# A change to a kernel

A Trainium2 kernel in raw Bass for eight cores. Each change is traced through the code before it is run; then its result is given, and at the end why.

## The inputs

From the reference program:

~~~python
D_MODEL = 2048
BATCH = 1
SEQ = 512
DEPTH = 1
D_MIX = D_MODEL
D_ATTN = D_MIX // 2
D_CONV = D_MIX - D_ATTN
ATTN_HEAD_DIM = 64
ATTN_VALUE_DIM = 2 * ATTN_HEAD_DIM
N_ATTN_HEADS = D_ATTN // ATTN_VALUE_DIM
QK_COLS = N_ATTN_HEADS * 2 * ATTN_HEAD_DIM
V_COLS = N_ATTN_HEADS * ATTN_VALUE_DIM
GLU_COLS = 2 * D_CONV
D_IN_PROJ = 2 * QK_COLS + V_COLS + GLU_COLS
CONV_WIDTH = 31
QUERY_BLOCK = 128
REL_BUCKETS = 32
REL_MAX_EXACT = REL_BUCKETS // 2
REL_MAX_DISTANCE = 128
PEER_HEADS = 8
PEER_N_KEYS = 128
PEER_N_EXPERTS = PEER_N_KEYS * PEER_N_KEYS
PEER_KEY_DIM = 256
PEER_HALF_DIM = PEER_KEY_DIM // 2
PEER_TOPK = 16
PEER_TOKEN_BLOCK = 128
LN_EPS = 1e-5
DEEPNORM_ALPHA = (2.0 * DEPTH) ** 0.25
DEEPNORM_BETA = (8.0 * DEPTH) ** -0.25
kernel_name = "hybrid_diffattn_conformer_peer_deepnorm"
_drawn_inputs = setup_inputs
def setup_inputs(seed: int = 0) -> dict:
    key = jax.random.key(seed)
    ks = jax.random.split(key, 24)
    f32 = jnp.float32
    nrm = lambda k, shape: jax.random.normal(k, shape, f32)
    L = DEPTH
    return {
        "x": nrm(ks[0], (BATCH, SEQ, D_MODEL)),
        "w_in": nrm(ks[1], (L, D_MODEL, D_IN_PROJ)) * D_MODEL ** -0.5,
        "b_glu": 0.02 * nrm(ks[2], (L, GLU_COLS)),
        "conv_w": nrm(ks[3], (L, CONV_WIDTH, D_CONV)) * CONV_WIDTH ** -0.5,
        "conv_b": 0.02 * nrm(ks[4], (L, D_CONV)),
        "conv_ln_g": 1.0 + 0.02 * nrm(ks[5], (L, D_CONV)),
        "conv_ln_b": 0.02 * nrm(ks[6], (L, D_CONV)),
        "lambda_q1": 0.1 * nrm(ks[7], (L, ATTN_HEAD_DIM)),
        "lambda_k1": 0.1 * nrm(ks[8], (L, ATTN_HEAD_DIM)),
        "lambda_q2": 0.1 * nrm(ks[9], (L, ATTN_HEAD_DIM)),
        "lambda_k2": 0.1 * nrm(ks[10], (L, ATTN_HEAD_DIM)),
        "subln_g": 1.0 + 0.02 * nrm(ks[11], (L, ATTN_VALUE_DIM)),
        "rel_bias": 0.1 * nrm(ks[12], (REL_BUCKETS, N_ATTN_HEADS)),
        "w_out": nrm(ks[13], (L, D_MIX, D_MODEL)) * (D_MIX ** -0.5) * DEEPNORM_BETA,
        "ln1_g": 1.0 + 0.02 * nrm(ks[14], (L, D_MODEL)),
        "ln1_b": 0.02 * nrm(ks[15], (L, D_MODEL)),
        "peer_wq": nrm(ks[16], (L, D_MODEL, PEER_HEADS * PEER_KEY_DIM)) * D_MODEL ** -0.5,
        "peer_keys": nrm(ks[17], (L, PEER_HEADS, 2, PEER_N_KEYS, PEER_HALF_DIM)) * PEER_HALF_DIM ** -0.5,
        "peer_u": nrm(ks[18], (L, PEER_N_EXPERTS, D_MODEL)) * D_MODEL ** -0.5,
        "peer_v": nrm(ks[19], (L, PEER_N_EXPERTS, D_MODEL)) * DEEPNORM_BETA,
        "ln2_g": 1.0 + 0.02 * nrm(ks[20], (L, D_MODEL)),
        "ln2_b": 0.02 * nrm(ks[21], (L, D_MODEL)),
    }
def setup_inputs(seed=0):
    import zlib
    import numpy as np
    out = dict(_drawn_inputs(seed))
    spreads = {}
    factors = {'b_glu': 2.91,
     'conv_ln_g': 2.832,
     'conv_ln_b': 3.117,
     'lambda_q2': 3.453,
     'lambda_k2': 5.172,
     'ln2_g': 8.247,
     'ln2_b': 7.945,
     'lambda_q1': 3.561,
     'lambda_k1': 4.627,
     'subln_g': 2.932}
    for name, (base, spread) in spreads.items():
        noise = np.random.default_rng([zlib.crc32(name.encode()), seed]).standard_normal(out[name].shape)
        drawn = base * np.exp(spread * noise) if base else spread * noise
        out[name] = __import__('jax').numpy.asarray(drawn.astype(out[name].dtype))
    for name, factor in factors.items():
        out[name] = (out[name] * factor).astype(out[name].dtype)
    return out
~~~

## The kernel

This version passes the check below. Parts that the changes do not touch are left out, as marked.

~~~python
import math
from contextlib import ExitStack
import numpy as np
import concourse.bass as bass
from concourse import mybir
from concourse.alu_op_type import AluOpType as ALU
F32 = mybir.dt.float32
F32R = mybir.dt.float32r
U32 = mybir.dt.uint32
ACT = mybir.ActivationFunctionType
AX_X = mybir.AxisListType.X
CORES = 8
P = 128
T = 512
OWN = T // CORES
D = 2048
KT = D // P
CB = 512
HEADS = 8
DH = 64
DC = 1024
CT = DC // P
TAPS = 31
HALO = TAPS - 1
CONV_T = HALO + OWN
CH_PAR = TAPS + 5
BUCKETS = 32
MAX_EXACT = BUCKETS // 2
MAX_DISTANCE = 128
PH = 8
NK = 128
TOPK = 16
EPS = 1e-5
ALPHA = 2.0 ** 0.25
LAMBDA_INIT = 0.8 - 0.6 * math.exp(-0.3 * 0)
MASKED = -1.0e30
TAKEN = -3.0e38
QK_COLS = HEADS * 2 * DH
V_COL0 = 2 * QK_COLS
GLU_COL0 = V_COL0 + HEADS * 2 * DH
BV = OWN - 1 + T
HALF = D // 2
LAST_CUTS = (0, CB, CB + CB // 2, HALF)
LK, UK = 4, 2
RAW_SLOTS = 6
HI_SLOTS = 6
KEY_SLOTS = 4
SLOT_BYTES = LK * 512 * 4
LATE_KEY_SLOTS = 2
ROOMS = RAW_SLOTS + KEY_SLOTS + 7 + LATE_KEY_SLOTS
BLOCK_UNITS = KT // UK
LOADS = ("KGGGGG" * 2 + "KGG" + "GQ" * 4 + "K" + "QQKQQKKK" + "O" * 5 + "XOXVVXVVXVVVVOO" + "A" * 8 + "W" * 16)
UNITS = len(LOADS) * LK // UK
def query_tile(r):
    return (0, 8, 4, 12)[r // 2] + r % 2 * UK
def value_part(n):
    return n // 2 % 2, n // 4 * 2 + n % 2
def at(kind, n):
    return 2 * [l for l, k in enumerate(LOADS) if k == kind][n // 2] + n % 2
def unit(u):
    return LOADS[u // 2], 2 * LOADS[:u // 2].count(LOADS[u // 2]) + u % 2
U_WQ = at("W", 0)
WIDE = [u for u in range(UNITS) if unit(u)[0] in "GKX"]
def wide_before(u):
    return sum(w < u for w in WIDE)
PRODUCTS = ((0, 0), (0, 1), (1, 0))
K_BANKS = (0, 1, 2, 3)
GLU_BANKS = (4, 5, 4, 5)
GLU_T_BANKS = (6, 7)
Q_BANKS = (4, 5)
QT_BANKS = (6, 4)
CONV_BANK, LOGIT_BANK, TURN_BANK = 4, 6, 7
PX_BANKS = (0, 1)
PX_KEPT = 8
PV_BANK = 7
AT_BANK = 6
ACC = (5, 4, 3, 2)
X1_BANKS = (6, 7, 0, 1)
LN_BANK = 7
QP_BANKS = (0, 1)
SC_BANKS = (6, 7)
TAIL = 96
REST = T - TAIL
STAGED = 2 * UK
PARTS = ((4, 16), (4, 8), (8, 12), (12, 16))
LAST_REST = ("G", 20)
TAIL_AT = ("G", 0)
REST_AT = {("K", 2): 1, ("K", 4): 2, ("K", 6): 3}
FIRST_SLOT, STAGE_SLOTS = 1, (0, 2)
SLOTS = 4 * TOPK
GB_ROWS = 16
GB1_BANKS = ((0, 1), (2, 3))
GB2_BANKS = ((3, 2), (0, 1))
GB2_AT = 24
SPREADS = 8
ROUTE_AFTER = {1: 8, 2: 14, 3: 22}
GATES_LATER = 3
FIRST_ROWS = 4
FIRST_LATE = U_WQ + 12
def bucket_ranges():
    out = [[] for _ in range(BUCKETS)]
    for n in range(T):
        b = n
        if n >= MAX_EXACT:
            b = MAX_EXACT + int(math.log(n / MAX_EXACT) / math.log(MAX_DISTANCE / MAX_EXACT) * (BUCKETS - MAX_EXACT))
            b = min(b, BUCKETS - 1)
        out[b].append(n)
    return [(o[0], o[-1]) if o else None for o in out]
def follow(kind, n):
    v = at(kind, n)
    w = wide_before(v) + HI_SLOTS
    return WIDE[w] if w < len(WIDE) else max(v, WIDE[-1])
FREE_AT = ([-1, -3, -1] + [-2] * (RAW_SLOTS - 3) + [at("K", 12 + n // 2) for n in range(KEY_SLOTS)]
           + [at("O", 0)] + [at("O", 3)] * 3 + [at("O", 7)] + [at("K", 14)] * LATE_KEY_SLOTS + [at("X", 7)] * 2)
def load_slots():
    free = list(FREE_AT)
    slots = []
    for l in range(UNITS // 2):
        slots.append(min(range(ROOMS), key=lambda s: free[s]))
        free[slots[-1]] = 2 * l + 1
    before = [max((k for k in range(l) if slots[k] == slots[l]), default=None) for l in range(len(slots))]
    return slots, before
def window_parts(u, tail, rest):
    if unit(u) == TAIL_AT:
        tail(0)
    if unit(u) in REST_AT:
        rest(REST_AT[unit(u)])
class Steps:
    def __init__(self, eng, sem):
        self.eng, self.sem, self.total = eng, sem, 0
    def __call__(self, ins):
        self.total += 1
        return ins.then_inc(self.sem, 1)
    def wait(self, behind=0):
        if self.total > behind:
            self.eng.wait_ge(self.sem, self.total - behind)
def layer(nc, first_rows, x_tailT, x_restT, x_loads, x_own, par, lam_rows, weights, rel_bias_t,
          gb_rows, keys_t, peer_u, peer_v, out):
    bias_rows = nc.dram_tensor("bias_rows", [HEADS, BV], F32, kind="Internal")
    BASE, END = 16512, 229344
    top = [BASE]
    def place(name, shape, dt, at=None):
        size = (int(np.prod(shape[1:])) * 4 + 31) // 32 * 32
        if at is None:
            at = top[0]
            top[0] += size
        assert at + size <= END, (name, at + size - END)
        return nc.alloc_sbuf_tensor_at(name, shape, dt, offset=at), at, at + size
    def fixed(name, shape, dt):
        return place(name, shape, dt)[0]
    actT, ACTT = place("actT", [P, KT, 2, T], F32R)[:2]
    RAW = place("rows", [P, RAW_SLOTS, LK, CB], F32)[1]
# ... lines 153 to 160 left out
    PR_END = top[0]
    x_tail, X_TAIL, MOMENTS_END = place("x_tail", [P, KT, TAIL], F32)
    MOMENTS = X_TAIL + KT * OWN * 4
# ... lines 164 to 201 left out
    PX = ACTT + (KEY_SLOTS + LATE_KEY_SLOTS) * SLOT_BYTES
# ... lines 203 to 254 left out
    def stage_x(kt):
        n = kt // UK
        col = ((n + n + kt % UK) * CB) if n else kt * CB
        return stages[n][:, col:col + CB]
    def stage_w(n):
        return stages[n][:, (1 - n) * UK * CB:(2 - n) * UK * CB].rearrange("p (j c) -> p j c", j=UK)
    def row_buffer(s):
        return raw[s][:, :, :].rearrange("p j c -> p (j c)")
    ctx = ExitStack()
    with ctx:
        psum = ctx.enter_context(nc.psum_tensor("psum", [P, 8, CB], F32))
        def sem(name):
            return ctx.enter_context(nc.semaphore(name))
# ... lines 268 to 299 left out
        ln_in, ln_stat, ln_halves, ln_step = sem("ln_in"), sem("ln_stat"), sem("ln_halves"), sem("ln_step")
# ... lines 301 to 311 left out
        PARAMS = 3 * 16
        def wait_low(eng, u):
            eng.wait_ge(unit_lo, wide_before(u) + 1)
# ... lines 315 to 322 left out
        def unit_rows(u, slots):
            l, k0 = u * UK // LK, u * UK % LK
            return slots[slot_of[l]][:, k0:k0 + UK, :]
        def unit_raw(u):
            return unit_rows(u, raw)
        def unit_low(u):
            return unit_rows(u, raw_low)
        block = ctx.enter_context(nc.Block())
        @block.sync
        def _(sp):
            def source(l):
                if LOADS[l] == "X":
                    return x_loads[LOADS[:l].count("X")]
                return weights[l - LOADS[:l].count("X")]
            def load(l):
                s = slot_of[l]
# ... lines 339 to 350 left out
            def load_tail(i):
                k0, k1 = PARTS[i]
                sp.dma_start(x_tail[:, k0:k1, :], x_tailT[:, k0:k1, :]).then_inc(tail_in, 16)
            def load_rest(i):
                k0, k1 = PARTS[i]
                sp.dma_start(x_rest[:, k0:k1, :], x_restT[:, k0:k1, :]).then_inc(rest_in[i], 16)
            def load_window(u):
                window_parts(u, load_tail, lambda i: None if i == len(PARTS) - 1 else load_rest(i))
                if unit(u) == LAST_REST:
                    load_rest(len(PARTS) - 1)
# ... lines 361 to 382 left out
            def mask_bias(h):
                pool.wait_ge(bias_in[h % 2], 16 * (h // 2 + 1))
                b = bias_t[0:OWN, h % 2, :]
                nc.gpsimd.tensor_tensor(bias_t[OWN:P, h % 2, :], b, pad_s[0:OWN, :], ALU.add).then_inc(bias_ok, 1)
                pool.wait_ge(bias_ok, 2 * h + 1)
                nc.gpsimd.tensor_tensor(b, b, pad_s[0:OWN, :], ALU.add).then_inc(bias_ok, 1)
            def pick_rows():
                pool.wait_ge(unit_used, at("X", 5) + 1)
                pool.wait_ge(consts, 7)
                nc.gpsimd.tensor_copy(row_pick[:, :, :], ident[0:GB_ROWS, 0:GB_ROWS].unsqueeze(2).broadcast_to([GB_ROWS, GB_ROWS, OWN])).then_inc(pick_ok, 1)
            def last_columns():
                pool.wait_ge(gb2_ok, 4)
                pool.wait_ge(y_z, 1)
                cols = slice(LAST_CUTS[2], HALF)
                nc.gpsimd.tensor_tensor(y[:, cols], y[:, cols], gb2[:, 0, cols], ALU.mult).then_inc(y_zg, 1)
                pool.wait_ge(y_zg, 1)
                nc.gpsimd.tensor_tensor(y[:, cols], y[:, cols], gb2[:, 1, cols], ALU.add).then_inc(y_pool, 1)
            def gather(table, slots, arrived, j):
                s = j % len(slots)
                if j < len(slots):
                    pool.wait_ge(unit_used, 2 * max(l for l in range(UNITS // 2) if slot_of[l] == slots[s]) + 2)
                nc.gpsimd.indirect_dma_start(row_buffer(slots[s]), None, table[0],
                                             bass.IndirectOffsetOnAxis(idx[:, j:j + 1], 0)).then_inc(arrived[s], 16)
            def gather_u(j):
                if j % TOPK == 0 and j or j == 1:
                    pool.wait_ge(idx_ok, j // TOPK + 1)
                if j >= len(u_slots):
                    pool.wait_ge(dot_ok, j - len(u_slots) + 1)
                gather(peer_u, u_slots, u_in, j)
            def gather_v(j):
                if j >= len(v_slots):
                    pool.wait_ge(v_used, j - len(v_slots) + 1)
                gather(peer_v, v_slots, v_in, j)
            def stage_own_rows(n):
                pool.wait_ge(stage_in[n], 16)
                for kt in range(n * UK, (n + 1) * UK):
                    last = nc.gpsimd.tensor_copy(x_tail[:, kt, TAIL - OWN:TAIL], stage_x(kt)[:, T - OWN:T])
                last.then_inc(stage_own, 1)
# ... lines 421 to 442 left out
        def _(act):
            def stage_high(kts):
                for kt in kts:
                    nc.scalar.activation(actT[:, kt, 0, :], stage_x(kt), ACT.Copy).then_inc(stage_hi, 1)
# ... lines 447 to 465 left out
            def tail_high(i):
                act.wait_ge(tail_in, 16)
                kts = slice(*PARTS[i])
                nc.scalar.activation(actT[:, kts, 0, REST:T], x_tail[:, kts, :], ACT.Copy).then_inc(tail_hi, 1)
            def rest_high(i):
                act.wait_ge(rest_in[i], 16)
                kts = slice(*PARTS[i])
                nc.scalar.activation(actT[:, kts, 0, 0:REST], x_rest[:, kts, :], ACT.Copy).then_inc(rest_hi, 1)
            def keep_keys(n, heads):
                act.wait_ge(unit_used, at("K", n) + 1)
                for h in heads:
                    nc.scalar.activation(kT[:, h, :], psum[:, K_BANKS[h % 4], :], ACT.Copy).then_inc(kT_ok, 1)
            def keep_glu(i, part):
                act.wait_ge(unit_used, at("G", (2 * i + part + 1) * BLOCK_UNITS - 1) + 1)
                if i:
                    act.wait_ge(glu_t, part + 1)
                nc.scalar.activation(glu_raw[:, part, :], psum[0:CONV_T, GLU_BANKS[2 * i + part], :], ACT.Copy).then_inc(glu_out, 1)
            def gate_sigmoid(i):
                act.wait_ge(glu_t, 2 * i + 1)
                act.wait_ge(par_in, PARAMS)
# ... lines 486 to 490 left out
            def keep_queries(b):
                act.wait_ge(unit_used, at("Q", b * BLOCK_UNITS + BLOCK_UNITS - 1) + 1)
                if b:
                    act.wait_ge(q_t, 1)
                nc.scalar.activation(qs[:, :], psum[:, Q_BANKS[b], :], ACT.Copy, scale=DH ** -0.5).then_inc(qs_ok, 1)
            def conv_mean():
                act.wait_ge(cl_sum, 1)
                nc.scalar.activation(conv_mu[:, :], psum[:, CONV_BANK, 0:OWN], ACT.Copy, scale=1.0 / DC).then_inc(cl_mu, 1)
            def conv_squares():
                act.wait_ge(cl_sub, 1)
                nc.scalar.activation(conv_sq[:, :, :], conv_y[:, :, :], ACT.Square).then_inc(cl_sq, 1)
            def conv_deviation():
                act.wait_ge(cl_sum, 2)
                nc.scalar.activation(conv_std[:, :], psum[:, CONV_BANK, 0:OWN], ACT.Sqrt, scale=1.0 / DC, bias=EPS).then_inc(cl_std, 1)
            def conv_swish():
                act.wait_ge(cl_mul, 1)
                for ct in range(CT):
                    nc.scalar.activation(mixT[:, CT + ct, :], conv_y[:, ct, :], ACT.Silu, scale=chan[:, ct, TAPS + 1:TAPS + 2],
                                         bias=chan[:, ct, TAPS + 2:TAPS + 3]).then_inc(mix_conv, 1)
            def load_bias(h):
                act.dma_start(bias_t[0:OWN, h % 2, :], bass.AP(bias_rows, h * BV, [[1, OWN], [1, T]])).then_inc(bias_in[h % 2], 16)
            def store_bias():
                act.wait_ge(bv_built, 1)
                act.dma_start(bias_rows.ap(), bv[:, :]).then_inc(bias_out, 16)
            def first_biases():
                act.wait_ge(bias_out, 16)
                load_bias(0)
                load_bias(1)
            def exps(h):
                act.wait_ge(at_max, h + 1)
                nc.scalar.activation(ex[:, h % 2, :], ex[:, h % 2, :], ACT.Exp, bias=neg_max[:, h:h + 1],
                                     accum_out=esum[:, h:h + 1]).then_inc(at_exp, 1)
                if h + 2 < HEADS:
                    load_bias(h + 2)
            def keep_map(h):
                act.wait_ge(p_ps, h + 1)
                nc.scalar.activation(pT_hi[:, :, h * OWN:(h + 1) * OWN], psum[:, TURN_BANK, 0:4 * OWN].rearrange("p (k t) -> p k t", k=4),
                                     ACT.Copy).then_inc(p_hi, 1)
            def keep_px(n):
                b, c = divmod(n, 4)
                if c < 3:
                    act.wait_ge(px_ps, 3 * b + c + 1)
                else:
                    act.wait_ge(unit_used, at("X", 2 * b + 1) + 1)
                if n >= PX_KEPT:
                    act.wait_ge(unit_used, at("V", 4 * (b - 2) + 3) + 1)
                nc.scalar.activation(pxT[:, n % PX_KEPT, :], psum[:, PX_BANKS[n % len(PX_BANKS)], :], ACT.Copy).then_inc(px_ok, 1)
            def head_squares():
                nc.scalar.activation(ms[:, 0:1], rsum[:, 0:1], ACT.Sqrt).then_inc(ms_ok, 1)
                act.wait_ge(ms_ok, 1)
                act.wait_ge(unit_used, at("V", KT - 1) + 1)
                for i in range(HEADS // 2):
                    nc.scalar.activation(sq_junk[:, i, :], psum[:, PV_BANK, i * P:(i + 1) * P], ACT.Square,
                                         accum_out=ms[:, i:i + 1]).then_inc(ms_ok, 1)
                act.wait_ge(ms_ok, HEADS // 2 + 1)
                nc.scalar.activation(ms[:, :], ms[:, :], ACT.Sqrt, scale=1.0 / P, bias=EPS).then_inc(ms_std, 1)
            def keep_attn():
                act.wait_ge(attn_t, 1)
                nc.scalar.activation(mixT[:, 0:HEADS, :], psum[:, AT_BANK, :].rearrange("p (k t) -> p k t", k=HEADS),
                                     ACT.Copy, scale=sub_g).then_inc(mix_attn, 1)
            def load_residual():
                act.wait_ge(unit_used, at("X", 3) + 1)
                act.dma_start(x1[:, HALF:D], x_own).then_inc(own_in, 16)
            def load_norm_rows():
                act.wait_ge(unit_used, at("X", 5) + 1)
                act.dma_start(gb_rows_s[:, :], gb_rows).then_inc(gb_in, 16)
            def keep_last_norm():
                act.wait_ge(gb2_ps, 4)
                for part in range(2):
                    for b in range(2):
                        nc.scalar.activation(gb2[:, part, b * CB:(b + 1) * CB], psum[:, GB2_BANKS[part][b], :], ACT.Copy).then_inc(gb2_ok, 1)
            def load_sub_keys():
                act.wait_ge(unit_used, at("V", KT - 1) + 1)
                act.dma_start(keysT[:, :, :], keys_t).then_inc(keys_in, 16)
            def first_deviation():
                act.wait_ge(ln_square, 1)
                nc.scalar.activation(ln_rstd[:, :], ln_var[:, :], ACT.Sqrt, bias=EPS).then_inc(ln_std, 1)
            def last_norm():
                act.wait_ge(y_var, 1)
                nc.scalar.activation(y_own[2][:, :], y_own[1][:, :], ACT.Sqrt, bias=EPS).then_inc(y_std, 1)
                act.wait_ge(y_shift, 1)
                act.wait_ge(gelu_ok, SLOTS)
                cols = slice(LAST_CUTS[2], HALF)
                nc.scalar.activation(y[:, cols], psum[:, ACC[1], LAST_CUTS[2] - CB:HALF - CB], ACT.Identity,
                                     scale=y_own[2][:, :], bias=y_own[3][:, :]).then_inc(y_z, 1)
            def keep_x1T(b):
                act.wait_ge(x1_t, b + 1)
                both = x1T[:, :, :].rearrange("p (h b k) t -> p b k h t", h=2, b=2)
                nc.scalar.activation(both[:, b, :, :, :], psum[:, X1_BANKS[b], :].rearrange("p (k h t) -> p k h t", k=4, h=2),
                                     ACT.Copy).then_inc(x1T_ok, 1)
            def x1_copy():
                act.wait_ge(ln_y, 2)
                act.wait_ge(x1_t, 2)
                nc.scalar.activation(x1[OWN:P, HALF:D], x1[OWN:P, 0:HALF], ACT.Copy).then_inc(x1_twin, 1)
                nc.scalar.activation(x1[0:OWN, HALF:D], x1[OWN:P, 0:HALF], ACT.Copy).then_inc(x1_twin, 1)
                act.wait_ge(x1_twin, 2)
                nc.scalar.activation(x1[OWN:P, 0:HALF], x1[0:OWN, 0:HALF], ACT.Copy).then_inc(x1_twin, 1)
            def keep_queries2(g):
                act.wait_ge(unit_used, U_WQ + (g + 1) * BLOCK_UNITS)
                nc.scalar.activation(qs2[:, g % 2, :], psum[:, ACC[g], :], ACT.Copy).then_inc(qs2_ok, 1)
            def gate_exp(g):
                act.wait_ge(diff_ok, g + 1)
                a = gate[:, g * TOPK:(g + 1) * TOPK]
                nc.scalar.activation(a, a, ACT.Exp).then_inc(g_exp, 1)
            def load_parameters():
                for dst, src in ((rel_t[:, :], rel_bias_t), (lam_in[:, :, :], lam_rows), (pars[:, :], par)):
                    act.dma_start(dst, src).then_inc(par_in, 16)
            def lambda_exp():
                act.wait_ge(lam_step, 2)
                nc.scalar.activation(lam_s[:, :], lam_s[:, :], ACT.Exp).then_inc(lam_exp, 1)
            after = {u: [] for u in range(UNITS)}
            def then(kind, n, task, *args):
                after[at(kind, n)].append(lambda: task(*args))
            def when_used(kind, n, task, *args):
                after[follow(kind, n)].append(lambda: task(*args))
            then("G", 1, load_parameters)
            then("G", 10, store_bias)
            then("G", 11, lambda_exp)
            when_used("G", 7, keep_glu, 0, 0)
            when_used("K", 2, gate_sigmoid, 0)
            when_used("K", 3, first_biases)
            when_used("G", 15, keep_glu, 0, 1)
            then("G", 27, keep_glu, 1, 0)
            then("K", 6, gate_sigmoid, 1)
            then("K", 7, keep_glu, 1, 1)
            then("K", 7, keep_queries, 0)
            then("K", 7, keep_keys, 7, range(0, 4))
            then("K", 13, exps, 0)
            then("K", 14, exps, 1)
            then("K", 15, keep_queries, 1)
            then("K", 15, keep_map, 0)
            then("K", 15, exps, 2)
            then("K", 15, keep_map, 1)
            then("K", 15, keep_keys, 11, range(4, 6))
            then("K", 15, exps, 3)
            then("K", 15, keep_map, 2)
            then("K", 15, exps, 4)
            then("K", 15, keep_map, 3)
            then("K", 15, conv_mean)
            then("K", 15, exps, 5)
            then("K", 15, conv_squares)
            then("X", 1, keep_map, 4)
            then("X", 1, conv_deviation)
            then("X", 1, conv_swish)
            then("X", 1, keep_map, 5)
            then("X", 1, exps, 6)
            then("X", 1, exps, 7)
            then("X", 1, keep_map, 6)
            then("X", 1, keep_map, 7)
            for n in range(KT):
                then("X", min(n // 4 * 2 + 3, 7), keep_px, n)
                if n == 7:
                    then("X", 7, load_residual)
                if n == 11:
                    then("X", 7, load_norm_rows)
            then("V", 15, head_squares)
            then("V", 15, load_sub_keys)
            then("O", 15, keep_attn)
            then("W", 5, first_deviation)
            for b in range(2):
                then("W", 5, keep_x1T, b)
            for g in range(3):
                then("W", (9, 21, 29)[g], keep_queries2, g)
            then("W", 10, x1_copy)
            then("W", 12, gate_exp, 0)
            for u in range(UNITS):
                window_parts(u, tail_high, rest_high)
                if u in WIDE:
                    high(u)
                for task in after.get(u, ()):
                    task()
            keep_queries2(3)
            for j in range(SLOTS):
                act.wait_ge(dot_ok, j + 1)
                nc.scalar.activation(gelu[:, j:j + 1], dots[:, j:j + 1], ACT.Gelu).then_inc(gelu_ok, 1)
                if j == GB2_AT:
                    keep_last_norm()
                for g, dots_before in ROUTE_AFTER.items():
                    if j == dots_before:
                        gate_exp(g)
            nc.scalar.activation(ms[:, 1:2], ms[:, 0:1], ACT.Sqrt)
            last_norm()
            store_half(act, 1)
        @block.tensor
        def _(pe):
            def parts(u):
                return hi[:, wide_before(u) % HI_SLOTS, :, :], unit_low(u)
            def key_unit(u, r):
                w = parts(u)
                for kk in range(UK):
                    kt = r * UK + kk
                    if kt < STAGED:
                        pe.wait_ge(stage_lo, kt + 1)
                    elif kk == 0 and ("K", r) in REST_AT:
                        pe.wait_ge(rest_lo, REST_AT["K", r])
                        pe.wait_ge(tail_lo, 1)
                    if u == 0 and kk:
                        wait_low(pe, 0)
                    for c in range(4):
                        for n, (wi, ai) in enumerate(PRODUCTS):
                            last = nc.tensor.matmul(psum[:, K_BANKS[c], :], w[wi][:, kk, c * P:(c + 1) * P], actT[:, kt, ai, :],
# ... lines 692 to 750 left out
            def value_unit(u, b, r):
                w = unit_raw(u)
                l = u * UK // LK
                if b == 0 and r == 0:
                    pe.wait_ge(alpha_ok, 1)
                    for half in range(2):
                        nc.tensor.matmul(psum[half * OWN:(half + 1) * OWN, PV_BANK, :], alpha_id[:, OWN:P], pad_s[0:OWN, :],
                                         start=True, stop=False)
                pe.wait_ge(raw_in[slot_of[l]], 16 * slot_of[:l + 1].count(slot_of[l]))
                for kk in range(UK):
# ... lines 761 to 763 left out
                    for c in range(4):
                        h = 4 * b + c
                        last = nc.tensor.matmul(psum[c % 2 * OWN:(c % 2 + 1) * OWN, PV_BANK, h // 2 * P:(h // 2 + 1) * P],
                                                pxT[:, kt % PX_KEPT, h * OWN:(h + 1) * OWN], w[:, kk, c * P:(c + 1) * P],
                                                start=False, stop=(kt == KT - 1 and h >= HEADS - 2))
# ... lines 769 to 782 left out
            def wq_unit(u, i, r):
                if i == 0:
                    pe.wait_ge(x1T_ok, r // 4 + 1)
                own_unit(u, query_tile(r), ACC[i], lambda kt: x1T[:, kt, :], r == 0, r == BLOCK_UNITS - 1)
            def glu_transposes(i, part):
                pe.wait_ge(glu_out, 2 * i + part + 1)
                if part:
# ... lines 790 to 794 left out
            def turn_queries(b):
                pe.wait_ge(qs_ok, b + 1)
                pe.wait_ge(conv_in_ok, 1)
                for h in range(4):
                    last = nc.tensor.transpose(psum[:, QT_BANKS[b], h * P:(h + 1) * P], qs[:, h * P:(h + 1) * P], ident[:, :])
                last.then_inc(q_t, 1)
            def conv_sums(n):
                pe.wait_ge(cl_tiles, n + 1)
                pe.wait_ge(qblk_ok, 2)
                nc.tensor.matmul(psum[:, CONV_BANK, 0:OWN], ones[:, :], conv_s[:, n, :], start=True, stop=True).then_inc(cl_sum, 1)
            def logits(h):
                if h % 4 == 0:
                    pe.wait_ge(qblk_ok, h // 4 + 1)
                if h:
                    pe.wait_ge(at_add, h)
                if h < 6:
                    pe.wait_ge(kT_ok, h + 1)
                else:
                    pe.wait_ge(kT_late, h - 5)
                nc.tensor.matmul(psum[:, LOGIT_BANK, :], qblk[:, h, :], kT[:, h, :], start=True, stop=True).then_inc(logit_ok, 1)
            def turn_maps(h):
                pe.wait_ge(map_w, h + 1)
                if h:
                    pe.wait_ge(p_lo, h)
                else:
                    pe.wait_ge(conv_in_ok, 2)
                for k in range(T // P):
                    last = nc.tensor.matmul(psum[:, TURN_BANK, k * OWN:(k + 1) * OWN], ex[:, h % 2, k * P:(k + 1) * P], jmat[:, h % 2, :],
                                            start=True, stop=True)
                last.then_inc(p_ps, 1)
            def attn_transposes():
                for i in range(HEADS // 2):
                    pe.wait_ge(attn_ok, i // 2 + 1)
                    last = nc.tensor.transpose(psum[:, AT_BANK, i * P:(i + 1) * P], attn[:, i * P:(i + 1) * P], ident[:, :])
                last.then_inc(attn_t, 1)
            def keep_clock(n, bank):
                for _ in range(n):
                    nc.tensor.matmul(psum[:, bank, 0:P], ones[:, :], ones[:, :], start=True, stop=True)
            def norm_rows(row, bank):
                for h in range(2):
                    last = nc.tensor.matmul(psum[h * OWN:(h + 1) * OWN, bank, :], row_pick[:, row + h, :], gb_rows_s[:, :], start=True, stop=True)
                return last
            def first_norm_rows(part):
                pe.wait_ge(gb_in, 16)
                pe.wait_ge(pick_ok, 1)
                for b in range(2):
                    norm_rows(4 * part + 2 * b, GB1_BANKS[part][b]).then_inc(gb1_ok, 1)
            def last_norm_rows():
                for part in range(2):
                    for b in range(2):
                        norm_rows(8 + 4 * part + 2 * b, GB2_BANKS[part][b]).then_inc(gb2_ps, 1)
            def join_first():
                pe.wait_ge(half_ok, 1)
                pe.wait_ge(ln_mvs, 1)
                for h in range(2):
                    last = nc.tensor.matmul(psum[h * OWN:(h + 1) * OWN, LN_BANK, 0:2], half_sum, ln_mv[:, :], start=True, stop=True)
                last.then_inc(ln_halves, 1)
            def x1_transposes(b):
                pe.wait_ge(ln_y, b + 1)
                for k in range(4):
                    last = nc.tensor.transpose(psum[:, X1_BANKS[b], k * P:(k + 1) * P],
                                               x1[:, (4 * b + k) * P:(4 * b + k + 1) * P], ident[:, :])
                last.then_inc(x1_t, 1)
            def scores(g):
                pe.wait_ge(qs2_ok, g + 1)
                for r in range(4):
                    last = nc.tensor.transpose(psum[:, QP_BANKS[g % 2], r * P:(r + 1) * P], qs2[:, g % 2, r * P:(r + 1) * P], ident[:, :])
                last.then_inc(qp_ps, 1)
                pe.wait_ge(qp_ok, g + 1)
                pe.wait_ge(keys_in, 16)
                if g == 2:
                    pe.wait_ge(idx_ok, 1)
                for r in range(4):
                    half, sub = divmod(r, 2)
                    head = half * PH // 2 + g
                    last = nc.tensor.matmul(psum[half * OWN:(half + 1) * OWN, SC_BANKS[g % 2], (g // 2 * 2 + sub) * NK:(g // 2 * 2 + sub + 1) * NK],
                                            qpT[:, g % 2, r, :], keysT[:, 2 * head + sub, :], start=True, stop=True)
                last.then_inc(sc_ps, 1)
            after = {u: [] for u in range(UNITS)}
            def then(kind, n, task, *args):
                after[at(kind, n)].append(lambda: task(*args))
            then("K", 2, glu_transposes, 0, 0)
            then("G", 19, glu_transposes, 0, 1)
            then("G", 27, glu_transposes, 1, 0)
            then("K", 6, glu_transposes, 1, 1)
            then("K", 7, turn_queries, 0)
            then("K", 8, logits, 0)
            then("K", 9, logits, 1)
            then("K", 10, turn_queries, 1)
            then("K", 10, turn_maps, 0)
            then("K", 10, logits, 2)
            then("K", 11, turn_maps, 1)
            then("K", 11, logits, 3)
            then("K", 12, turn_maps, 2)
            then("K", 12, logits, 4)
            then("K", 13, turn_maps, 3)
            then("K", 13, logits, 5)
            then("K", 13, conv_sums, 0)
            then("K", 14, turn_maps, 4)
            then("K", 14, conv_sums, 1)
            then("K", 15, turn_maps, 5)
            then("K", 15, logits, 6)
            then("O", 2, logits, 7)
            then("O", 5, turn_maps, 6)
            then("O", 7, turn_maps, 7)
            then("O", 15, attn_transposes)
            then("A", 15, first_norm_rows, 0)
            then("A", 15, join_first)
            then("A", 15, first_norm_rows, 1)
            then("A", 15, x1_transposes, 0)
            then("A", 15, keep_clock, 2, PV_BANK)
            then("W", 1, x1_transposes, 1)
            then("W", 7, scores, 0)
            then("W", 20, scores, 1)
            then("W", 28, scores, 2)
            pe.wait_ge(consts, 2)
            keep_clock(20, GLU_BANKS[0])
            pe.wait_ge(consts, 7)
            for u in range(UNITS):
                if u == 0:
                    pe.wait_ge(first_lo, 1)
                elif u in WIDE:
                    wait_low(pe, u)
                kind, n = unit(u)
                if kind == "G":
                    glu_unit(u, n // BLOCK_UNITS, n % BLOCK_UNITS)
                elif kind == "K" and n < BLOCK_UNITS:
                    key_unit(u, n)
                elif kind == "K":
                    key_pair_unit(u, (n - BLOCK_UNITS) // 4, n % 4)
                elif kind == "Q":
                    query_unit(u, n // BLOCK_UNITS, n % BLOCK_UNITS)
                elif kind == "X":
                    map_unit(u, n // 2, n)
                elif kind == "V":
                    value_unit(u, *value_part(n))
                elif kind == "W":
                    wq_unit(u, n // BLOCK_UNITS, n % BLOCK_UNITS)
                else:
                    rows_unit(u, "OA".index(kind), n // CT, n % CT)
                for task in after[u]:
                    task()
            scores(3)
            def add_rows(j):
                pe.wait_ge(spread_ok, j + 1)
                pe.wait_ge(v_in[j % len(v_slots)], 16 * (j // len(v_slots) + 1))
                for b in range(2):
                    for h in range(2):
                        last = nc.tensor.matmul(psum[h * OWN:(h + 1) * OWN, ACC[b], :], spread[:, j % SPREADS, :],
                                                row_buffer(v_slots[j % len(v_slots)])[:, (2 * h + b) * CB:(2 * h + b + 1) * CB],
                                                start=False, stop=j == SLOTS - 1)
                    if j == SLOTS - 1:
                        last.then_inc(sum_ok, 1)
                if j < SLOTS - 1:
                    last.then_inc(v_used, 1)
            def join_halves():
                pe.wait_ge(half_ok, 1)
                pe.wait_ge(y_moments, 1)
                for h in range(2):
                    last = nc.tensor.matmul(psum[h * OWN:(h + 1) * OWN, SC_BANKS[0], 0:2], half_sum, y_mv[:, :], start=True, stop=True)
                last.then_inc(y_halves, 1)
            pe.wait_ge(qs2_ok, 4)
            last_norm_rows()
            pe.wait_ge(x1_twin, 3)
            for b in range(2):
                for h in range(2):
                    nc.tensor.matmul(psum[h * OWN:(h + 1) * OWN, ACC[b], :], alpha_id[:, 0:OWN],
                                     x1[0:OWN, (2 * h + b) * CB:(2 * h + b + 1) * CB], start=True, stop=False)
            for j in range(SLOTS):
                add_rows(j)
                if j == SLOTS - 3:
                    keep_clock(10, QP_BANKS[0])
            join_halves()
        @block.vector
        def _(dve):
            def stage_low(kts):
                for kt in kts:
                    dve.wait_ge(stage_hi, kt + 1)
                    nc.vector.tensor_tensor(actT[:, kt, 1, :], stage_x(kt), actT[:, kt, 0, :].bitcast(F32), ALU.subtract).then_inc(stage_lo, 1)
            def low(u):
                if u == 0:
                    stage_low([0])
                    dve.wait_ge(first_hi, 1)
                    nc.vector.tensor_tensor(unit_low(0)[:, 0, :], stage_w(0)[:, 0, :], hi[:, 0, 0, :].bitcast(F32),
                                            ALU.subtract).then_inc(first_lo, 1)
                    stage_low([1])
                    dve.wait_ge(unit_hi, 1)
                    nc.vector.tensor_tensor(unit_low(0)[:, 1, :], stage_w(0)[:, 1, :], hi[:, 0, 1, :].bitcast(F32),
                                            ALU.subtract).then_inc(unit_lo, 1)
                    return
# ... lines 985 to 992 left out
            def tail_low(i):
                dve.wait_ge(tail_hi, i + 1)
                kts = slice(*PARTS[i])
                nc.vector.tensor_tensor(actT[:, kts, 1, REST:T], x_tail[:, kts, :], actT[:, kts, 0, REST:T].bitcast(F32),
                                        ALU.subtract).then_inc(tail_lo, 1)
            def rest_low(i):
                dve.wait_ge(rest_hi, i)
                kts = slice(*PARTS[i])
                nc.vector.tensor_tensor(actT[:, kts, 1, 0:REST], x_rest[:, kts, :], actT[:, kts, 0, 0:REST].bitcast(F32),
                                        ALU.subtract).then_inc(rest_lo, 1)
# ... lines 1003 to 1012 left out
            def lambda_sums():
                nc.vector.tensor_tensor(lam_pr[:, :, :], lam_in[:, 0:4:2, :], lam_in[:, 1:4:2, :], ALU.mult).then_inc(lam_step, 1)
                dve.wait_ge(lam_step, 1)
                nc.vector.reduce_sum(lam_s[:, :], lam_pr[:, :, :], AX_X).then_inc(lam_step, 1)
                nc.vector.tensor_scalar(sub_g, sub_g, 1.0 - LAMBDA_INIT, None, ALU.mult).then_inc(lam_step, 1)
# ... lines 1018 to 1036 left out
            conv = Steps(dve, conv_step)
            def conv_taps(i, t0, t1):
                half = slice(4 * i, 4 * i + 4)
                dve.wait_ge(conv_in_ok, i + 1)
                def of_channel(n):
                    return chan[:, half, n:n + 1].broadcast_to([P, 4, OWN])
                def products(tap):
                    return conv_pr[tap % 3][:, :, :]
                def multiply(tap):
                    conv.wait(1)
                    conv(nc.vector.tensor_tensor(products(tap), conv_in[:, half, tap:tap + OWN], of_channel(tap), ALU.mult))
# ... lines 1048 to 1065 left out
            def over_channels(t):
                return t[:, :].unsqueeze(1).broadcast_to([P, CT, OWN])
            def sum_tiles(src):
                return nc.vector.reduce_sum(conv_s[:, 0 if src is conv_y else 1, :], src[:, :, :].rearrange("p c t -> p t c"), AX_X)
            def conv_sum():
                conv.wait()
                sum_tiles(conv_y).then_inc(cl_tiles, 1)
            def conv_square_sum():
                dve.wait_ge(cl_sq, 1)
                sum_tiles(conv_sq).then_inc(cl_tiles, 1)
            def conv_centre():
                dve.wait_ge(cl_mu, 1)
                nc.vector.tensor_tensor(conv_y[:, :, :], conv_y[:, :, :], over_channels(conv_mu), ALU.subtract).then_inc(cl_sub, 1)
            def conv_scale():
                dve.wait_ge(cl_std, 1)
                nc.vector.reciprocal(conv_std[:, :], conv_std[:, :]).then_inc(cl_rstd, 1)
                dve.wait_ge(cl_rstd, 1)
                nc.vector.tensor_tensor(conv_y[:, :, :], conv_y[:, :, :], over_channels(conv_std), ALU.mult).then_inc(cl_mul, 1)
# ... lines 1084 to 1099 left out
            def map_low(h):
                dve.wait_ge(p_hi, h + 1)
                heads = slice(h * OWN, (h + 1) * OWN)
                nc.vector.tensor_tensor(pT_lo[:, :, heads], psum[:, TURN_BANK, 0:4 * OWN].rearrange("p (k t) -> p k t", k=4),
                                        pT_hi[:, :, heads].bitcast(F32), ALU.subtract).then_inc(p_lo, 1)
            def keep_late_keys():
                dve.wait_ge(unit_used, at("K", 15) + 1)
                for h in (6, 7):
                    nc.vector.tensor_copy(kT[:, h, :], psum[:, K_BANKS[h % 4], :]).then_inc(kT_late, 1)
            def head_norm():
# ... lines 1110 to 1113 left out
                for i in (0, 2):
                    nc.vector.tensor_tensor(a3[:, i:i + 2, :], psum[:, PV_BANK, i * P:(i + 2) * P].rearrange("p (h c) -> p h c", c=P),
                                            ms[:, i:i + 2].unsqueeze(2).broadcast_to([P, 2, P]), ALU.mult).then_inc(attn_ok, 1)
            def halves_factor():
                dve.wait_ge(p_ps, HEADS)
                nc.vector.tensor_scalar(half_sum, pair_sum[:, :], 0.5, None, ALU.mult).then_inc(half_ok, 1)
# ... lines 1120 to 1165 left out
            def join_queries2(g):
                dve.wait_ge(qp_ps, g + 1)
                both = psum[:, QP_BANKS[g % 2], :].rearrange("p (r n t) -> p r t n", r=4, n=2)
                nc.vector.reduce_sum(qpT[:, g % 2, :, :], both, AX_X).then_inc(qp_ok, 1)
            def first_expert():
                route(nc.vector.tensor_copy(top_f[:, :, 0:1], top_i[:, :, 0:1]))
                route.wait()
                route(nc.vector.scalar_tensor_tensor(name_f[:, 0:1], top_f[:, 0, 0:1], float(NK), top_f[:, 1, 0:1], ALU.mult, ALU.add))
                route.wait()
                nc.vector.tensor_copy(idx[:, 0:1], name_f[:, 0:1]).then_inc(idx_first, 1)
            def route_head(g):
                dve.wait_ge(sc_ps, 1 if g == 0 else PH // 2)
                route.wait()
                found = psum[:, SC_BANKS[g % 2], g // 2 * 2 * NK:(g // 2 + 1) * 2 * NK].rearrange("p (r n) -> p r n", r=2)
                top16(found, sc2, top_v, top_i, 2, first_expert if g == 0 else None)
                route.wait()
                first = bass.AP(top_v, 0, [[2 * TOPK, P], [1, TOPK], [0, TOPK]])
                second = bass.AP(top_v, TOPK, [[2 * TOPK, P], [0, TOPK], [1, TOPK]])
                route(nc.vector.tensor_tensor(cand[:, 0, :].rearrange("p (a b) -> p a b", a=TOPK), first, second, ALU.add))
                route(nc.vector.tensor_copy(top_f[:, :, :], top_i[:, :, :]))
                route.wait()
                top16(cand, cand2, best_v, best_c, 1)
                route.wait()
                route(nc.vector.tensor_scalar(pick_u[:, 0, :], best_c[:, 0, :], 4, None, ALU.logical_shift_right))
                route(nc.vector.tensor_scalar(pick_u[:, 1, :], best_c[:, 0, :], 15, None, ALU.bitwise_and))
                route.wait()
                route(nc.vector.tensor_copy(pick_f[:, :, :], pick_u[:, :, :]))
                route.wait()
                one = [t[:, 0, :].rearrange("p (k a) -> p k a", k=TOPK) for t in (cand, cand2)]
                for half in range(2):
                    rank = bass.AP(pick_f, half * TOPK, [[2 * TOPK, P], [1, TOPK], [0, TOPK]])
                    places = bass.AP(iota_top, 0, [[TOPK, P], [0, TOPK], [1, TOPK]])
                    route(nc.vector.tensor_tensor(one[half], rank, places, ALU.is_equal))
                for half in range(2):
                    names = bass.AP(top_f, half * TOPK, [[2 * TOPK, P], [0, TOPK], [1, TOPK]])
                    route.wait(1)
                    route(nc.vector.tensor_tensor(one[half], one[half], names, ALU.mult))
                for half in range(2):
                    route.wait(1)
                    route(nc.vector.reduce_sum(ij[:, half, :], one[half], AX_X))
                route.wait()
                route(nc.vector.scalar_tensor_tensor(name_f[:, :], ij[:, 0, :], float(NK), ij[:, 1, :], ALU.mult, ALU.add))
                route.wait()
                s = slice(g * TOPK, (g + 1) * TOPK)
                known = 1 if g == 0 else 0
                nc.vector.tensor_copy(idx[:, g * TOPK + known:(g + 1) * TOPK], name_f[:, known:]).then_inc(idx_ok, 1)
                nc.vector.tensor_tensor(gate[:, s], best_v[:, 0, :], bass.AP(best_v, 0, [[TOPK, P], [0, TOPK]]),
                                        ALU.subtract).then_inc(diff_ok, 1)
            def gates(g):
                e = gate[:, g * TOPK:(g + 1) * TOPK]
                dve.wait_ge(g_exp, g + 1)
                route(nc.vector.reduce_sum(gsum[:, 0:1], e, AX_X))
                route.wait()
                route(nc.vector.reciprocal(gsum[:, 1:2], gsum[:, 0:1]))
                route.wait()
                nc.vector.tensor_scalar(e, e, gsum[:, 1:2], None, ALU.mult).then_inc(gate_ok, 1)
            def dot(j):
                s = j % len(u_slots)
                dve.wait_ge(u_in[s], 16 * (j // len(u_slots) + 1))
                row = row_buffer(u_slots[s])
                nc.vector.scalar_tensor_tensor(row, row, 1.0, x1[:, :], ALU.mult, ALU.mult, accum_out=dots[:, j:j + 1]).then_inc(dot_ok, 1)
            def spread_weight(j):
                dve.wait_ge(gelu_ok, j + 1)
                dve.wait_ge(gate_ok, j // TOPK + 1)
                if j >= SPREADS:
                    dve.wait_ge(v_used, j - SPREADS + 1)
                nc.vector.tensor_scalar(spread[:, j % SPREADS, :], pair_sum[:, :], gelu[:, j:j + 1], gate[:, j:j + 1],
                                        ALU.mult, ALU.mult).then_inc(spread_ok, 1)
            after = {u: [] for u in range(UNITS)}
            def then(kind, n, task, *args):
                after[at(kind, n)].append(lambda: task(*args))
            def when_used(kind, n, task, *args):
                after[follow(kind, n)].append(lambda: task(*args))
            then("G", 6, bias_by_distance)
            then("G", 7, lambda_sums)
            then("G", 13, map_signs)
            then("G", 23, glu_value, 0)
            then("G", 25, conv_taps, 0, 0, 4)
            then("G", 27, conv_taps, 0, 4, 8)
            then("G", 29, conv_taps, 0, 8, 12)
            then("G", 31, conv_taps, 0, 12, 14)
            then("K", 7, conv_taps, 0, 14, 29)
            then("K", 7, glu_value, 1)
            then("K", 7, query_blocks, 0)
            then("K", 9, conv_taps, 0, 29, 31)
            then("K", 9, conv_taps, 1, 0, 5)
            then("K", 11, softmax_start, 0)
            then("K", 11, conv_taps, 1, 5, 11)
            then("K", 11, map_weights, 0)
            then("K", 11, softmax_start, 1)
            then("K", 11, conv_taps, 1, 11, 18)
            then("K", 13, query_blocks, 1)
            then("K", 13, map_weights, 1)
            then("K", 13, map_low, 0)
            then("K", 13, softmax_start, 2)
            then("K", 13, conv_taps, 1, 18, 23)
            then("K", 13, map_weights, 2)
            then("K", 13, map_low, 1)
            then("K", 13, softmax_start, 3)
            then("K", 15, conv_taps, 1, 23, 27)
            then("K", 15, map_weights, 3)
            then("K", 15, map_low, 2)
            then("K", 15, softmax_start, 4)
            then("K", 15, conv_taps, 1, 27, 31)
            then("K", 15, conv_sum)
            then("K", 15, map_weights, 4)
            then("K", 15, map_low, 3)
            then("K", 15, softmax_start, 5)
            then("K", 15, conv_centre)
            then("K", 15, map_weights, 5)
            then("K", 15, conv_square_sum)
            then("X", 1, map_low, 4)
            then("X", 1, conv_scale)
            then("X", 1, keep_late_keys)
            then("X", 1, map_low, 5)
            then("X", 1, softmax_start, 6)
            then("X", 1, softmax_start, 7)
            then("X", 1, map_weights, 6)
            then("X", 1, map_weights, 7)
            then("X", 1, map_low, 6)
            then("X", 1, map_low, 7)
            then("X", 1, halves_factor)
            then("V", 15, head_norm)
            for b in range(2):
                then("A", CT * b + CT - 1, add_mix, b)
            then("W", 2, first_norm)
            then("W", 7, join_queries2, 0)
            then("W", 11, route_head, 0)
            for u in range(FIRST_LATE):
                window_parts(u, tail_low, rest_low)
                if u in WIDE:
                    low(u)
                for task in after[u]:
                    task()
            j = 0
            for u in range(FIRST_LATE, UNITS):
                if u == FIRST_LATE:
                    gates(0)
                    dve.wait_ge(x1_twin, 3)
                if u in (U_WQ + 21, U_WQ + 29):
                    join_queries2((u - U_WQ) // 8 - 1)
                if u % 4 == 3:
                    dot(j)
                    j += 1
            join_queries2(3)
            done = 0
            while j < SLOTS:
                dot(j)
                j += 1
                while done < j:
                    spread_weight(done)
                    done += 1
                for g, dots_before in ROUTE_AFTER.items():
                    if j == dots_before:
                        route_head(g)
                    if j == dots_before + GATES_LATER:
                        gates(g)
            last = Steps(dve, y_step)
            for b in range(2):
                dve.wait_ge(sum_ok, b + 1)
                nc.vector.bn_stats(y_stats[:, b, :], psum[:, ACC[b], :]).then_inc(y_stat, 1)
            dve.wait_ge(y_stat, 2)
            nc.vector.bn_aggr(y_mv[:, :], y_stats[:, :, :].rearrange("p a s -> p (a s)")).then_inc(y_moments, 1)
            dve.wait_ge(y_moments, 1)
            dve.wait_ge(y_halves, 1)
            mean, var = psum[:, SC_BANKS[0], 0:1], psum[:, SC_BANKS[0], 1:2]
            last(nc.vector.tensor_tensor(y_own[0][:, :], y_mv[:, 0:1], mean, ALU.subtract))
            last.wait()
# ... lines 1334 to 1348 left out
def in_slot_order(rows):
    return rows.reshape(-1, P, rows.shape[1]).transpose(1, 0, 2).reshape(P, LK * CB)
def weight_loads(w_in, w_out, wq):
    loads = []
    for l, kind in enumerate(LOADS):
        n = 2 * LOADS[:l].count(kind)
        b, r = divmod(n, BLOCK_UNITS)
        w, col = w_in, 0
# ... lines 1357 to 1370 left out
            tiles = [w_out[(kt + (CT if kind == "O" else 0)) * P:][:P, h * HALF + b * CB:][:, :CB] for kt in (r, r + 1) for h in range(2)]
# ... lines 1372 to 1378 left out
def kernel(x, w_in, b_glu, conv_w, conv_b, conv_ln_g, conv_ln_b, lambda_q1, lambda_k1, lambda_q2, lambda_k2, subln_g,
# ... lines 1380 to 1414 left out
    args = {n: nc.dram_tensor(n, a.shape, F32, kind="ExternalInput").ap() for n, a in in_maps[0].items()}
    out = nc.dram_tensor("out", (OWN, D), F32, kind="ExternalOutput").ap()
# ... lines 1417 to 1420 left out
~~~

## The check

Each version is built for the chip and then run in the instruction-level simulator with its race detector on. The run must end, and the outputs must be finite and agree with the reference within bounds. A version can fail by a data race, a semaphore race, a deadlock, NaN or inf, wrong values, a read of memory that it has not written, or a refusal by the build. The simulator fills memory that was never written with NaN and refuses most reads of bytes that still belong to an earlier tile.

## Change 1, to the kernel above

~~~diff
--- before.py
+++ after.py
@@ -49,7 +49,7 @@
 LATE_KEY_SLOTS = 2
 ROOMS = RAW_SLOTS + KEY_SLOTS + 7 + LATE_KEY_SLOTS
 BLOCK_UNITS = KT // UK
-LOADS = ("KGGGGG" * 2 + "KGG" + "GQ" * 4 + "K" + "QQKQQKKK" + "O" * 5 + "XOXVVXVVXVVVVOO" + "A" * 8 + "W" * 16)
+LOADS = ("KGGG" + "KGGGGGGG" + "KGG" + "GQ" * 4 + "K" + "QQKQQKKK" + "O" * 5 + "XOXVVXVVXVVVVOO" + "A" * 8 + "W" * 16)
 UNITS = len(LOADS) * LK // UK
 def query_tile(r):
     return (0, 8, 4, 12)[r // 2] + r % 2 * UK
@@ -607,8 +607,8 @@
             then("G", 10, store_bias)
             then("G", 11, lambda_exp)
             when_used("G", 7, keep_glu, 0, 0)
-            when_used("K", 2, gate_sigmoid, 0)
-            when_used("K", 3, first_biases)
+            when_used("G", 10, gate_sigmoid, 0)
+            when_used("G", 11, first_biases)
             when_used("G", 15, keep_glu, 0, 1)
             then("G", 27, keep_glu, 1, 0)
             then("K", 6, gate_sigmoid, 1)
@@ -873,7 +873,7 @@
             after = {u: [] for u in range(UNITS)}
             def then(kind, n, task, *args):
                 after[at(kind, n)].append(lambda: task(*args))
-            then("K", 2, glu_transposes, 0, 0)
+            then("G", 10, glu_transposes, 0, 0)
             then("G", 19, glu_transposes, 0, 1)
             then("G", 27, glu_transposes, 1, 0)
             then("K", 6, glu_transposes, 1, 1)
@@ -901,6 +901,7 @@
             then("A", 15, first_norm_rows, 0)
             then("A", 15, join_first)
             then("A", 15, first_norm_rows, 1)
+            then("A", 15, keep_clock, 7, PV_BANK)
             then("A", 15, x1_transposes, 0)
             then("A", 15, keep_clock, 2, PV_BANK)
             then("W", 1, x1_transposes, 1)
@@ -1244,13 +1245,13 @@
             then("G", 27, conv_taps, 0, 4, 8)
             then("G", 29, conv_taps, 0, 8, 12)
             then("G", 31, conv_taps, 0, 12, 14)
-            then("K", 7, conv_taps, 0, 14, 29)
+            then("K", 7, conv_taps, 0, 14, 26)
             then("K", 7, glu_value, 1)
             then("K", 7, query_blocks, 0)
-            then("K", 9, conv_taps, 0, 29, 31)
-            then("K", 9, conv_taps, 1, 0, 5)
+            then("K", 9, conv_taps, 0, 26, 31)
+            then("K", 9, conv_taps, 1, 0, 2)
             then("K", 11, softmax_start, 0)
-            then("K", 11, conv_taps, 1, 5, 11)
+            then("K", 11, conv_taps, 1, 2, 11)
             then("K", 11, map_weights, 0)
             then("K", 11, softmax_start, 1)
             then("K", 11, conv_taps, 1, 11, 18)
~~~

### Trace

1. The hunks in order.
- LOADS: `"KGGGGG" * 2` becomes `"KGGG" + "KGGGGGGG"`. This moves K loads and G loads in the stream, and with them some `at`, `follow` and `REST_AT` positions and the weight order.
- ACT tasks: `gate_sigmoid, 0` and `first_biases` are now hung on G 10 and G 11. Among the semaphores are glu_t, par_in, bias_out, bias_in; the buffer of `first_biases` is bias_t.
- PE task: `glu_transposes, 0, 0` goes from K 2 to G 10. Semaphores are glu_out and glu_t.
- PE task: a new `keep_clock, 7, PV_BANK` stands after `first_norm_rows, 1`. It touches PSUM bank 7, columns 0 to 127.
- DVE tasks: the `conv_taps` cuts are moved, for half 0 (26 instead of 29) and half 1 (2 instead of 5).

2. LOADS positions. Both strings give 12 loads with 2 K and 10 G, so the later letters keep their places. Two units make a load. K loads were 0, 6, 12 and are now 0, 4, 12. G loads were 1,2,3,4,5,7,8,... and are now 1,2,3,5,6,7,8,... So K 2 and K 3 move from units 12, 13 to 8, 9. G 6, 7, 8, 9 move from units 8 to 11 to units 10 to 13. G 10 stays at unit 14 and everything after it is the same. `weight_loads` enumerates LOADS with `n = 2 * LOADS[:l].count(kind)`, so the weights follow the letters; its column lines are left out.

3. Does the earlier K 2 meet its x rows? `REST_AT` names ("K", 2): 1, so SP, ACT and DVE reach part 1 at unit 8. PE in `key_unit(u, 2)` has kt = 4 and kk = 0, and waits `rest_lo` 1 and `tail_lo` 1. ACT does `rest_high(1)` before `high(8)`, waiting `rest_in[1]` 16; DVE does `rest_low(1)` before `low(8)`, waiting `rest_hi` 1. The tail was issued at G 0, unit 2. No cycle appears, since `load_rest` itself waits for nothing. The placement of x_rest is left out, so its neighbours in SBUF cannot be checked; part 2 stays at unit 24 and part 3 is still loaded at G 20, unit 26.

4. Can the GLU hand-over deadlock? `keep_glu, 0, 0` is at `follow("G", 7)`: v = 11, w = 17, so after `high(17)`; it waits `unit_used` at least 12. PE runs `glu_transposes(0, 0)` after unit 14, waiting `glu_out` 1. If a hi slot is reused after six wide units, as `follow` counts it, `high(17)` needs unit 11 used, which PE finishes before it stands at the wait. The distance is 17 to 14, as 15 to 12 was before. The body of `high` is left out.

5. `gate_sigmoid, 0` comes after `high(20)` (v = 14, w = 20). It waits `glu_t` 1, given by the transposes after unit 14. Nothing that PE needs up to that point comes from ACT beyond unit 17, so the wait is met. `glu_value, 0` on DVE stays at G 23, unit 29, after this. Bank 4 is next filled by G 16 at unit 20, after PE itself waited `glu_out` 1 at unit 14, so the evacuation is ordered.

6. `first_biases` comes after `high(21)` and waits `bias_out` 16. `store_bias` is at ACT unit 14 and waits `bv_built`. DVE builds it at G 6, now unit 10, whose low needs only highs up to unit 10. `lambda_sums` at unit 11 precedes ACT's `lambda_exp` at unit 15, which waits `lam_step` 2. These close.

7. The convolution cuts. Half 0 runs 0-4, 4-8, 8-12, 12-14, 14-26, 26-31; half 1 runs 0-2, 2-11, 11-18, 18-23, 23-27, 27-31. Each covers all 31 taps once, in the same order, on the same engine. The visible multiply uses `conv.wait(1)` and `tap % 3` by absolute tap, so a cut does not change the slot. The accumulate lines are left out. No fault is visible.

8. The added clock matmuls. The PE order after A 15 is `first_norm_rows(0)`, `join_first`, `first_norm_rows(1)`, new `keep_clock(7, PV_BANK)`, `x1_transposes(0)`. Which bank does each write?
- `join_first` writes `psum[h * OWN:(h + 1) * OWN, LN_BANK, 0:2]` with LN_BANK = 7, then `last.then_inc(ln_halves, 1)`.
- `first_norm_rows(1)` writes GB1_BANKS[1] = (2, 3); its waits `gb_in` 16 and `pick_ok` 1 were already met by part 0.
- `keep_clock` writes `psum[:, bank, 0:P]` with PV_BANK = 7 and `start=True`.
So the seven matmuls overwrite columns 0 and 1 of bank 7 on all 128 partitions, exactly the joined moments.

9. Is the reader of those moments done by then? The only output of `join_first` is in PSUM bank 7. Its consumer must wait for `ln_halves` and then read columns 0:2; the body of `first_norm` is left out, but the printed final norm has the same shape: DVE waits `y_halves` and reads `psum[:, SC_BANKS[0], 0:1]` and `1:2`. Between the increment of `ln_halves` and the first added matmul, PE waits for nothing that follows such a read. The only wait that does, `pe.wait_ge(ln_y, b + 1)`, is in `x1_transposes(0)`, behind the added matmuls.

10. Could a queue order save it? The reader is on another engine than the matmuls, and the Trainium skill's architecture page says engines run in parallel and synchronise only through semaphores. The reader starts once `ln_halves` arrives, while PE goes on with two pairs of row matmuls and then bank 7. Nothing orders read and write. The Trainium skill's PSUM page adds that a TensorE write and a reader in one bank and quadrant at the same time raise a collision. Should the matmul land first, the reader would find 128, the sum of ones by ones, as mean and variance.

11. The older `keep_clock(2, PV_BANK)` comes after `x1_transposes(0)`. That waits `ln_y` 1, an output of the normalisation that uses the moments, so that call is held behind the read. The new call lacks this wait. `attn` reads of bank 7 are already over, because `attn_ok` gates the transposes earlier, so those are not a second fault.

12. Weighing. The load shift, GLU hand-over, bias hand-over and tap cuts close on the printed waits. The added clock matmuls in bank 7 are unordered against the read of the `join_first` moments on every schedule. Wrong statistics may follow, but the unordered access is met first by the race detector. The forecast is a data race in PSUM bank 7.

Verdict before the run: it fails with a data race (chance of passing: 3 in 100).

### Result

The version failed with a data race.

~~~text
PsumBankConflict: PSUM bank conflict (core 0): DVE READ(psum) and the earlier PE WRITE(psum) both use PSUM bank 7, partitions 0-31, and nothing orders them: the earlier instruction is PE instruction #1100 and engine DVE is only synchronized with PE instructions through #1090.
Prior Instruction I-2769 :  PE Matmult out=[dt.float32@psum_set+3584:[[4096, 128], [1, 128]]] in=[dt.float32@ones_72_set:[[128, 128], [1, 128]], dt.float32@ones_72_set:[[128, 128], [1, 128]]] start_tensor_calc=True stop_tensor_calc=True tile_size=(128, 128) tile_position=(0, 0) 
Current Instruction I-3924 : DVE TensorTensor wait:S[ln_halves]>=1 out=[dt.float32@ln_dev_86_set:[[1, 128], [1, 1]]] in=[dt.float32@ln_mv_85_set:[[2, 128], [1, 1]], dt.float32@psum_set+3584:[[4096, 128], [1, 1]]] op=AluOpType.subtract  update:S[ln_step]++1
~~~

## Trying a fix

Step 8 found it: the earlier PE Matmult at `psum_set+3584` (7 × 512) is the added `keep_clock` in bank 7; DVE's subtract after `ln_halves` is the reader. The matmuls need a bank without readers; bank 6 suits, as `x1_transposes(0)` overwrites it next on PE.

~~~diff
--- before.py
+++ after.py
@@ -902,5 +902,5 @@
             then("A", 15, join_first)
             then("A", 15, first_norm_rows, 1)
-            then("A", 15, keep_clock, 7, PV_BANK)
+            then("A", 15, keep_clock, 7, X1_BANKS[0])
             then("A", 15, x1_transposes, 0)
             then("A", 15, keep_clock, 2, PV_BANK)
~~~

The seven matmuls now leave the joined moments in bank 7 alone. Bank 6 was last read by `keep_attn`, whose `mixT` output the A units need, so that read is likely ordered before A 15. Only PE writes it next. The older two-matmul call stays behind `ln_y`. The risks are the left-out wait on `mix_attn` and a later fault hidden by the first one; both look small. Chance of passing: 94 in 100.

The patched version passed the check.

The run confirms that, with the seven matmuls in bank 6, neither the race in bank 7 nor another fault is reported; the patched version was not run on a chip. The patch cures the fault, adds no wait and gives up no part of the change. That `keep_attn` has read bank 6 before A 15 rests on a left-out wait, as the forecast said. Bank 7 before `join_first` would be another place, if the earlier reads of it are over, as step 11 finds.

## Why change 1 failed

The deciding rule is the message's and the Trainium skill's: engines are ordered only by semaphores, from its architecture page, and PSUM must be guarded by bank and quadrant, from its PSUM page. Before the change the next write to bank 7 after `join_first` was the two-matmul `keep_clock`, and the `ln_y` wait held it back; the later writes there, such as `x1_transposes(1)`, stand behind that wait too. On a chip (not run) that page foresees a collision error and wrong reads, and without a collision the moments may be overwritten before they are read, so a run on a chip can go wrong too.

The trace in hindsight. The forecast was right. Steps 8 to 10 decided it, and they hold: the shared bank 7, the absent wait, and the reader on another engine.

The result settles step 9's inference: `first_norm` is left out, and its read was deduced from the final norm; the message shows the DVE subtract waiting on `ln_halves`. Step 11's order rests on `ln_y` being signalled after that read, in the same left-out body. Step 10's value 128 assumes that `ones` holds ones; its fill is left out. The accumulate lines in step 7, the `high` body in step 4 and the x_rest placement in step 3 were unseen. The patched version keeps the new LOADS order, hand-overs and tap cuts, and it passed, so those doubts close as far as the simulator goes.

To carry over. When dummy matmuls are added to keep the TensorE clock up, find every result still unread in the bank they write, under all of that bank's names, and the wait that orders its last read before them.
